# A change to a kernel

A Trainium2 kernel in raw Bass. Each change is traced through the code before it is run; then its result is given, and at the end why.

## The inputs

From the reference program:

~~~python
D_MODEL = 1024
BATCH = 1
SEQ = 256
DEPTH = 2
DEC_BATCH = 1
DEC_SEQ = 32
PAST_LEN = 128
CHUNK = 64
EPS = 1e-6
ROPE_THETA = 10000.0
NEG = -1e30
A_HEADS = 8
A_KV_HEADS = 2
A_GROUP = A_HEADS // A_KV_HEADS
A_HEAD_DIM = 64
WINDOW = 128
WIN_CHUNKS = WINDOW // CHUNK
A_SCALE = A_HEAD_DIM ** -0.5
B_HEADS = 8
B_NOPE = 64
B_ROPE = 32
B_V = 64
B_QK = B_NOPE + B_ROPE
Q_LORA = 256
KV_LORA = 128
B_SCALE = B_QK ** -0.5
Q_BLOCK = 128
MIX_WIDTH = A_HEADS * A_HEAD_DIM + B_HEADS * B_V
S0 = A_HEADS * A_HEAD_DIM
S1 = S0 + A_KV_HEADS * A_HEAD_DIM
S2 = S1 + A_KV_HEADS * A_HEAD_DIM
S3 = S2 + Q_LORA
S4 = S3 + KV_LORA
IN_WIDTH = S4 + B_ROPE
D_FF = 2816
N_EXPERTS = 8
TOP_K = 2
N_DENSE = (DEPTH + 1) // 2
N_MOE = DEPTH // 2
kernel_name = 'hybrid_swa_sink_mla_streaming_step'
~~~

The reference program's inputs, by name, type and shape:

~~~text
x_prompt: float32 [1, 256, 1024]
x_sample: float32 [1, 32, 1024]
cache_swa_k: float32 [2, 1, 128, 2, 64]
cache_swa_v: float32 [2, 1, 128, 2, 64]
cache_mla_ckv: float32 [2, 1, 128, 128]
cache_mla_krope: float32 [2, 1, 128, 32]
ln_attn: float32 [2, 1024]
w_in: float32 [2, 1024, 1184]
a_q_norm: float32 [2, 64]
a_k_norm: float32 [2, 64]
a_sinks: float32 [2, 8]
b_cq_norm: float32 [2, 256]
b_w_uq: float32 [2, 256, 768]
b_ckv_norm: float32 [2, 128]
b_w_ukv: float32 [2, 128, 1024]
b_qn_norm: float32 [2, 64]
b_qr_norm: float32 [2, 32]
b_kn_norm: float32 [2, 64]
b_kr_norm: float32 [2, 32]
w_o: float32 [2, 1024, 1024]
ln_ffn: float32 [2, 1024]
ffn_w_gate: float32 [1, 1024, 2816]
ffn_w_up: float32 [1, 1024, 2816]
ffn_w_down: float32 [1, 2816, 1024]
moe_router: float32 [1, 1024, 8]
moe_w_gate: float32 [1, 8, 1024, 2816]
moe_w_up: float32 [1, 8, 1024, 2816]
moe_w_down: float32 [1, 8, 2816, 1024]
~~~

## The kernel

This version passes the check below. Parts that the changes do not touch are left out, as marked.

~~~python
from contextlib import ExitStack
import concourse.bass as bass
from concourse import mybir
F32 = mybir.dt.float32
F32R = mybir.dt.float32r
I32 = mybir.dt.int32
U32 = mybir.dt.uint32
ALU = mybir.AluOpType
ACT = mybir.ActivationFunctionType
AX_X = mybir.AxisListType.X
P = 128
D = 1024
KD = D // P
SEQ, DEC = 256, 32
TOK = SEQ + DEC
ROWS = [P, P, DEC]
TOFF = [0, P, 2 * P]
CHUNK, WINDOW = 64, 128
HEADS, KVH, HD = 8, 2, 64
GRP = HEADS // KVH
NOPE, ROPE, VD, QK = 64, 32, 64, 96
# ... lines 22 to 24 left out
IN_W = S4 + ROPE
DFF = 2816
FT = DFF // P
# ... lines 28 to 32 left out
KOFF = [0, 128, 256, 384]
# ... lines 34 to 36 left out
KEYS_OF = [(0, 1), (0, 2), (2, 4)]
GRAN = DEC
MAIN = P // GRAN - 1
SLOTS = MAIN * GRAN
ROUNDS = (TOK + SLOTS - 1) // SLOTS
NJ = NE * ROUNDS
CW = 1024
# ... lines 44 to 51 stand in the diff
DW = 2 * P
DCH = DFF // DW
RING = 6
DENSE_PAIRS = 3
MOE_RING = 12
SLOT_W = 2048
ABSENT = 1000.0
CONST = {}
_at = 0
for _name, _w in (("ident", P), ("upper", P), ("ones", P), ("iota", P), ("c64", 2 * HD), ("s64", 2 * HD),
# ... lines 62 to 140 left out
DENSE = [(m, i) for i in range(DCH) for m in ("gate", "up")] + [("down", c, g) for c in range(2) for g in range(6)]
# ... lines 142 to 151 left out
def expert_plan():
    order = []
    for c in range(CHUNKS + 1):
        if c == 2:
            order += [("down", 0, h) for h in range(4)]
        if c < CHUNKS:
            order += [(m, c, h) for m in ("gate", "up") for h in range(4)]
    return order + [("down", c, h) for c in (1, 2) for h in range(4)]
def ffn_jobs():
    jobs = [(m, i) for i in range(DCH) for m in ("gate", "up")]
# ... lines 162 to 165 left out
def build(nc, a, out, consts):
# ... lines 167 to 176 left out
    before = {}
# ... lines 178 to 191 left out
    place.update({key: ("bank", n) for b in BANKED for n, key in enumerate(b)})
# ... lines 193 to 200 left out
    with ExitStack() as ctx:
        def sb(name, shape, dt=F32):
            return ctx.enter_context(nc.sbuf_tensor(name, shape, dt))
        def sem(name):
            return ctx.enter_context(nc.semaphore(name))
# ... lines 206 to 238 left out
        XN, HT = 0, 3 * D
# ... lines 240 to 254 left out
        carve = Carve(PHASE)
# ... lines 256 to 285 left out
        carve = Carve(PHASE + 2 * SLOT_W * DENSE_PAIRS)
# ... lines 287 to 292 left out
        xg = at("xg", HT, [P, KD, SLOTS])
# ... lines 294 to 297 left out
        carve = Carve(PHASE + 16384, 64)
        cnt = carve("cnt", 16)
        pick = carve("pick", 3, SLOTS, dt=F32R)
        next_gate = carve("next_gate", 3)
        slot_gate = carve("slot_gate", 1)
        next_row = carve("next_row", 1, dt=U32)
# ... lines 304 to 311 stand in the diff
        carve = Carve(PHASE + 24320, 64)
        xT1 = carve("xT1", KD, P)
        ln_wide = yT[:, :, :, :].rearrange("p a b c -> p (a b c)")[:, 0:D]
        route = Carve(attention_end)
        assert route.at >= carve.at
        everything = route("routing", 640 - 16)
        lg, mx8, idf, oh1, oh2, goh, gtmp = (everything[:, 32 * i:32 * i + 3 * NE].rearrange("p (t e) -> p t e", t=3) for i in range(7))
        both = everything[:, 96:160].rearrange("p (j x) -> p j x", j=2)
        dlt = everything[:, 224:236].rearrange("p (t x) -> p t x", t=3)
        gate, possel = (everything[:, c0:c0 + 3 * (NJ + 1)].rearrange("p (t x) -> p t x", t=3) for c0 in (240, 320))
# ... lines 322 to 326 left out
        ps = ctx.enter_context(nc.psum_tensor("ps", [P, 8, 512], F32))
# ... lines 328 to 340 left out
        unit_used = sem("unit_used")
# ... lines 342 to 392 left out
        table_out = sem("table_out")
# ... lines 394 to 404 left out
        xg_high = sem("xg_high")
# ... lines 406 to 408 left out
        row_halves = sem("row_halves")
        xn_high = sem("xn_high")
        xn_split = sem("xn_split")
        gathered = sem("gathered")
        rows_out = sem("rows_out")
        xgT_half = sem("xgT_half")
# ... lines 415 to 423 stand in the diff
        row_split = sem("row_split")
        sums_in = sem("sums_in")
        sel_ready = sem("sel_ready")
        y_half = sem("y_half")
        y_high = sem("y_high")
        y_low = sem("y_low")
# ... lines 430 to 440 left out
        def found(key):
# ... lines 442 to 444 left out
            if family == "bank":
                return bank_full, bank_out, key[3], n + 1, key[3], 1
            return ffn_full, ffn_out, n % 4, n // 4 + 1, 2 * (n % 4), 2
        def pair(key, rows=P):
            *_, b, n = found(key)
            return ps[0:rows, b:b + n, :].rearrange("p a b -> p (a b)")
        def slot(key, n, w):
            s = slot_of[key]
            return ring[:, s, 0:n * w].rearrange("p (n w) -> p n w", n=n)
        def w_ukv(l, half):
            key, at_ = ((("in", l, 2, 0), KD * (IN_W - 1024)), (("uq", l), 2 * HEADS * QK))[half]
# ... lines 456 to 473 stand in the diff
        def wait_out(eng, key):
            _, emptied, i, n, *_ = found(key)
            eng.wait_ge(emptied[i], n)
        def wait_room(eng, key):
            _, emptied, i, n, *_ = found(key)
            if n > 1:
# ... lines 480 to 504 left out
        for n, key in enumerate(DENSE):
            if key[0] != "down":
# ... lines 507 to 519 left out
        def dense_size(key):
            return SLOT_W if key[0] != "down" or key[2] < 5 else SLOT_W // 2
# ... lines 522 to 528 left out
        def _(sp):
            for t in TILES:
                src = a["x_sample"][0] if t == 2 else a["x_prompt"][0, t * P:(t + 1) * P, :]
                sp.dma_start(xres[0:ROWS[t], t, :], src).then_inc(loaded_x[t], 16)
            def source(key):
# ... lines 534 to 540 left out
                if kind in ("gate", "up"):
# ... lines 542 to 560 left out
            for key in plan:
# ... lines 562 to 575 left out
                else:
                    src, n, w = source(key)
                    sp.dma_start(slot(key, n, w), src).then_inc(w_ready[slot_of[key]], 16)
# ... lines 579 to 581 left out
            def load_unit(u, e):
                kind, c, h = EXPERT[u]
                if kind != "down":
                    n, wd = 2, WIDTH[c]
                    src = a["moe_w_" + kind][0, bass.ds(e, 1)].rearrange("o (k p) n -> p (o k) n", p=P)[:, 2 * h:2 * h + 2, CW * c:CW * c + wd]
                else:
                    n, wd = KUNIT[c][h], D
                    k0 = CW // P * c + sum(KUNIT[c][0:h])
                    src = a["moe_w_down"][0].rearrange("e (k p) n -> p (e k) n", p=P)[:, bass.ds(e * FT + k0, n), :]
                sp.dma_start(unit_at(u)[:, 0:n * wd].rearrange("p (n w) -> p n w", n=n), src).then_inc(unit_in[u % MOE_RING], 16)
# ... lines 592 to 620 left out
        def _(pool):
# ... lines 622 to 637 left out
            for l in range(DEPTH):
# ... lines 639 to 668 left out
                def rope_part(i):
# ... lines 670 to 678 left out
                    dst = qkb[0:r, i % 2, :].rearrange("p (h w) -> p h w", h=HEADS)
                    pool.tensor_copy(dst[:, :, NOPE:QK], bh(own, HEADS)).then_inc(rope_ready, 1)
# ... lines 681 to 712 left out
                pool.tensor_tensor(tick[:, i:i + 1], C("ident")[:, 0:1], C("ident")[:, 0:1], ALU.mult)
# ... lines 714 to 720 left out
            pool.wait_ge(table_out, 1)
# ... lines 722 to 727 left out
            with pool.Fori(0, last) as j:
                pool.wait_ge(table_out, j + 2)
# ... lines 730 to 751 left out
        def _(act):
# ... lines 753 to 758 left out
            def split_hi(src, n, hi, size):
                A(hi[:, 0:size], src[:, 0:size], ACT.Copy).then_inc(hi_ready, 1)
# ... lines 761 to 789 left out
            for l in range(DEPTH):
                for step in ACT_ORDER[l]:
# ... lines 792 to 851 left out
                    elif kind == "tqbe":
# ... lines 853 to 855 left out
                        v = ps[:, 1, 0:3 * P].rearrange("p (i c) -> p i c", c=P)
                        A(ckvT[:, k0:k0 + P], v[:, 2, :], ACT.Copy)
                        A(cqT[:, :, TOFF[t]:TOFF[t] + P], v[:, 0:2, :], ACT.Copy).then_inc(latent_out, 1)
                    elif kind == "isq":
# ... lines 860 to 869 left out
                        else:
# ... lines 871 to 873 left out
                            A(vb[0:r, t, :].rearrange("p (h c) -> p h c", h=HEADS), kv[:, :, NOPE:NOPE + VD], ACT.Copy).then_inc(vb_ready, 1)
# ... lines 875 to 882 left out
                    elif kind == "tie":
# ... lines 884 to 888 left out
                        dst = qTb[0:QK, :, TOFF[t]:TOFF[t] + r] if what == "q" else kTb[0:QK, :, KOFF[t]:KOFF[t] + r]
                        if what == "q":
                            act.wait_ge(gain_set, 1)
                            free(A(dst, v, ACT.Copy, scale=gain_q[0:QK, l:l + 1]), ("titem", l, i))
                        else:
                            free(A(dst, v, ACT.Copy), ("titem", l, i))
                    elif kind == "e":
# ... lines 896 to 899 left out
                        if t == 2:
                            n, w = KVH, P + DEC
                            src = pair(("s", l, g))
                        else:
                            n, w = (HEADS, P) if t == 0 else (4, 2 * P)
                            src = sp_[:, b, :]
                        if typ == "a":
                            A(es[:, g % 4, 0:n], dsk[:, g % 4, 0:n], ACT.Exp)
                        for h in range(n):
                            c0 = 512 * h if t == 2 else w * h
                            ins = A(sp_[:, b, w * h:w * h + w], src[:, c0:c0 + w], ACT.Exp, bias=nb[:, g % 4, h:h + 1],
# ... lines 911 to 915 left out
                    elif kind == "pe":
# ... lines 917 to 922 left out
                        if t < 2:
                            free(A(pT[:, b, :], pair(key), ACT.Copy), key)
                        else:
                            v = pair(key).rearrange("p (g k c) -> p g k c", g=4, k=2)[:, 0:KVH]
                            dst = pT[:, b, :].rearrange("p (g k c) -> p g k c", g=4, k=2)[:, 0:KVH]
                            A(dst[:, :, 0, :], v[:, :, 0, :], ACT.Copy)
                            free(A(dst[0:DEC, :, 1, :], v[0:DEC, :, 1, :], ACT.Copy), key)
                    elif kind == "oe":
# ... lines 931 to 934 left out
                        free(A(hT[:, k0:k0 + n, TOFF[t]:TOFF[t] + P], pair(key)[:, 0:P * n].rearrange("p (k c) -> p k c", k=n), ACT.Copy), key)
                    elif kind == "toe":
# ... lines 937 to 939 left out
                        free(A(hT[:, :, TOFF[t]:TOFF[t] + ROWS[t]], v, ACT.Copy), ("to", l, t))
                    elif kind == "th":
# ... lines 942 to 944 left out
                        if t == 1:
                            for k0 in (0, 4):
# ... lines 947 to 950 left out
                                A(hT_hi[:, k0:k0 + 4, P:2 * P], hT[:, k0:k0 + 4, P:2 * P], ACT.Copy).then_inc(tok_hi, 1)
                            continue
                        wait_out(act, ("hf", 0, t))
                        A(hT_hi[:, :, TOFF[t]:TOFF[t] + ROWS[t]], hT[:, :, TOFF[t]:TOFF[t] + ROWS[t]], ACT.Copy).then_inc(tok_hi, 1)
                    elif kind == "xh":
# ... lines 956 to 959 left out
                        A(xn_hi[0:r, t, :], xn[0:r, t, :], ACT.Copy).then_inc(xn_high, 1)
# ... lines 961 to 979 left out
                if l == 0:
                    def activations(i):
                        b = i % 2
                        wait_full(act, ("gate", i))
                        if i >= 2:
                            wait_out(act, ("up", i - 2))
                        g = pair(("gate", i)).rearrange("p (f c) -> p f c", f=2)[:, :, 0:TOK]
                        free(A(sg[:, b, :, :], g, ACT.Silu), ("gate", i))
                    def act_high(i):
                        wait_out(act, ("up", i))
                        A(aT_hi[:, 2 * i:2 * i + 2, :], aa[:, i % 2, :, :], ACT.Copy).then_inc(dense_hi, 1)
                    def down_out(c):
                        for h in range(2):
# ... lines 993 to 996 left out
                            free(A(yT[:, h, :, :], v, ACT.Copy), ("dn", c, h))
                    for n in range(DENSE_PAIRS, ND):
# ... lines 999 to 1002 left out
                        if n == DENSE.index(("down", 0, 5)) + DENSE_PAIRS:
# ... lines 1004 to 1008 left out
            A(xn_hi[:, 1, 0:512], xn[:, 1, 0:512], ACT.Copy).then_inc(xn_high, 1)
# ... lines 1010 to 1012 left out
            A(xn_hi[:, 1, 512:D], xn[:, 1, 512:D], ACT.Copy).then_inc(xn_high, 1)
            act.dma_start(xs_rows[TOFF[1]:TOFF[1] + P, :], xn[:, 1, :]).then_inc(scaled_saved, 16)
            A(warm[:, 1:2], warm[:, 0:1], ACT.Copy).then_inc(y_taken, 1)
            for half in range(2):
                act.wait_ge(gathered, half + 1)
                A(xr[0:SLOTS, 512 * half:512 * half + 512], ps[0:SLOTS, 4 + half, :], ACT.Copy).then_inc(rows_out, 1)
            def tokens_first_half(count, b):
                A(xg[:, 0:4, :], ps[:, b, :].rearrange("p (k c) -> p k c", c=P)[:, :, 0:SLOTS], ACT.Copy).then_inc(xg_high, 1)
            act.wait_ge(xgT_half, 1)
            tokens_first_half(1, 2)
            act.wait_ge(plan_ready, 1)
            more = act.value_load(nround[0:1, 0:1], min_val=0, max_val=ROUNDS - 1)
            def expert(j, final):
                A(warm[:, 0:1], warm[:, 0:1], ACT.Silu)
                def silu(c):
# ... lines 1028 to 1039 stand in the diff
                    for g in range(MAIN):
                        ins = A(y_out[GRAN * g:GRAN * g + GRAN, D_LANE:D], wide(6)[SLOTS:P, D_TAIL * g:D_TAIL * g + D_TAIL], ACT.Copy)
                    ins.then_inc(y_tail, 1)
                    A(y_out[0:SLOTS, 0:D_LANE], wide(6)[0:SLOTS, 0:D_LANE], ACT.Copy, scale=slot_gate[0:SLOTS, 0:1])
                    act.wait_ge(y_tail, j + 1)
                    A(y_out[0:SLOTS, D_LANE:D], y_out[0:SLOTS, D_LANE:D], ACT.Copy, scale=slot_gate[0:SLOTS, 0:1]).then_inc(y_taken, 1)
                def last_output():
                    act.wait_ge(row_moved, j + 1)
                    act.wait_ge(y_half, 1)
                    A(y_hi[0:SLOTS, 0:512], ps[0:SLOTS, 6, :], ACT.Copy, scale=slot_gate[0:SLOTS, 0:1]).then_inc(y_high, 1)
                    for g in range(MAIN):
                        if D_TAIL * (g + 1) > 512:
                            act.wait_ge(y_half, 2)
                        ins = A(y_out[GRAN * g:GRAN * g + GRAN, D_LANE:D], wide(6)[SLOTS:P, D_TAIL * g:D_TAIL * g + D_TAIL], ACT.Copy)
                    ins.then_inc(y_tail, 1)
                    A(y_hi[0:SLOTS, 512:D_LANE], ps[0:SLOTS, 7, 0:D_LANE - 512], ACT.Copy, scale=slot_gate[0:SLOTS, 0:1]).then_inc(y_high, 1)
# ... lines 1056 to 1069 stand in the diff
                    output()
            last = act.snap(more * NE + (NE - 1))
            with act.Fori(0, last) as j:
                expert(j, False)
            expert(last, True)
        @block.vector
        def _(dve):
# ... lines 1077 to 1085 left out
            def split_lo(src, n_done, hi, lo, size):
                dve.wait_ge(hi_ready, n_done)
                V.tensor_tensor(lo[:, 0:size], src[:, 0:size], hi[:, 0:size].bitcast(F32), ALU.subtract).then_inc(lo_ready, 1)
# ... lines 1089 to 1127 left out
            def rotate(dst, src, name, l, t, heads, t1, t2, perm=False):
                rc, rsn, w = rot[name]
                r, cls, hw = ROWS[t], min(t, 1), w // 2
                x = src.rearrange("p (h w) -> p h w", h=heads) if len(src.shape) == 2 else src
# ... lines 1132 to 1136 left out
                if perm:
                    u = u.rearrange("p (g i) w -> p g i w", g=KVH)
                    v = v.rearrange("p (g i) w -> p g i w", g=KVH)
                    dst = dst.rearrange("p (i g w) -> p g i w", g=KVH, i=GRP)
                    for g in range(KVH):
                        ins = V.tensor_tensor(dst[:, g], u[:, g], v[:, g], ALU.add)
                    return ins
                return V.tensor_tensor(dst, u, v, ALU.add)
# ... lines 1145 to 1150 left out
            def expert_tables():
# ... lines 1152 to 1157 left out
                link(V.tensor_tensor(prow, C("ident"), C("iota"), ALU.mult))
# ... lines 1159 to 1177 left out
            for l in range(DEPTH):
                for step in DVE_ORDER[l]:
# ... lines 1180 to 1186 left out
                    elif kind == "ln":
                        dve.wait_ge(ln_done, 1)
                        V.tensor_copy(ln_cols[:, :], ps[:, 0, 0:4 * KD]).then_inc(ln_evac, 1)
# ... lines 1190 to 1286 left out
                    elif kind == "i2":
# ... lines 1288 to 1296 left out
                        dst = qkb[0:r, i % 2, :].rearrange("p (h w) -> p h w", h=HEADS)
                        if what == "q":
# ... lines 1299 to 1303 left out
                            rotate(dst[:, :, NOPE:QK], rt0[0:r, :], "b_qr_norm", l, t, HEADS, tmp2[:, 0:256], tmp2[:, 256:512]).then_inc(item_ready, 1)
                        else:
                            dve.wait_ge(vb_ready, [n for n, (k_, _) in enumerate(ITEMS) if k_ == "k"].index(i) + 1 + KEYS * l)
                            x = v.rearrange("p (h w) -> p h w", h=HEADS)
                            free(V.tensor_tensor(dst[:, :, 0:NOPE], x[:, :, 0:NOPE], bc(rsi[0:r, 0:8], NOPE), ALU.mult), ("item", l, i))
                    elif kind == "sm":
# ... lines 1310 to 1321 left out
                        else:
                            n, w = (HEADS, P) if t == 0 else (4, 2 * P)
                            src = pair(key).rearrange("p (h c) -> p h c", h=n)
                            dst = sp_[:, b, :].rearrange("p (h c) -> p h c", h=n)
                            free(V.tensor_tensor(dst, src, bh(C("mask0" if t == 0 else "mask1" + typ), n), ALU.add), key)
                            wait_out(dve, key)
                            link(V.reduce_max(mx[:, g % 4, 0:n], dst, AX_X))
# ... lines 1329 to 1396 left out
                if l == 0:
                    dense_lo_part(2)
                    def activations(i):
# ... lines 1400 to 1402 left out
                        wait_out(dve, ("gate", i))
# ... lines 1404 to 1410 left out
                    for n in range(DENSE_PAIRS, ND):
# ... lines 1412 to 1415 left out
                        if n == DENSE.index(("down", 0, 5)) + DENSE_PAIRS:
# ... lines 1417 to 1430 left out
            def row_of(marks_, rows_):
                V.scalar_tensor_tensor(out=next_row[0:SLOTS, :], in0=marks_, scalar=pcol[0:SLOTS, 1:2], in1=rows_,
                                       op0=ALU.add, op1=ALU.max).then_inc(table_out, 1)
# ... lines 1434 to 1446 left out
            def picks(col):
                V.tensor_copy(tag[:, :, 0:1], gate[:, :, col])
                picked(col)
            def table(count):
                dve.wait_ge(table_full, count)
                V.tensor_copy(next_gate[0:SLOTS, :], ps[0:SLOTS, 4, 0:3]).then_inc(gate_out, 1)
                dve.wait_ge(gate_out, count)
                row_of(next_gate[0:SLOTS, 2:3], next_gate[0:SLOTS, 1:2])
            def tokens_second_half(b):
                V.tensor_copy(xg[:, 4:8, :], ps[:, b, :].rearrange("p (k c) -> p k c", c=P)[:, :, 0:SLOTS]).then_inc(xg_ready, 1)
# ... lines 1457 to 1463 left out
            for q in range(ROUNDS):
                ins = V.tensor_tensor(gate[:, :, NE * q:NE * q + NE], goh[:, :, :], gtmp[:, :, :], ALU.add)
# ... lines 1466 to 1468 left out
            dve.wait_ge(table_full, 1)
            V.tensor_copy(next_gate[0:SLOTS, :], ps[0:SLOTS, 7, 0:3]).then_inc(gate_out, 1)
            dve.wait_ge(gate_out, 1)
            row_of(next_gate[0:SLOTS, 2:3], next_gate[0:SLOTS, 1:2])
            dve.wait_ge(plan_ready, 1)
            more = dve.value_load(nround[0:1, 0:1], min_val=0, max_val=ROUNDS - 1)
            def expert(j, final):
# ... lines 1476 to 1501 stand in the diff
            expert(last, True)
            def result_low(n, src, c):
                dve.wait_ge(y_high, n)
                V.scalar_tensor_tensor(out=y_lo[0:SLOTS, c], in0=src, scalar=slot_gate[0:SLOTS, 0:1], in1=y_hi[0:SLOTS, c].bitcast(F32),
                                       op0=ALU.mult, op1=ALU.subtract).then_inc(y_low, 1)
            def result_rows(half):
                c = slice(512 * half, 512 * half + 512)
                dve.wait_ge(rows_full, 2 * half + 1)
                V.tensor_tensor(xres[:, 0:2, c], xres[:, 0:2, c], ps[:, 2 * half:2 * half + 2, :], ALU.add).then_inc(rows_summed, 1)
                dve.wait_ge(rows_full, 2 * half + 2)
                V.tensor_tensor(xres[0:DEC, 2, c], xres[0:DEC, 2, c], ps[0:DEC, 4 + half, :], ALU.add).then_inc(rows_summed, 1)
            result_low(1, ps[0:SLOTS, 6, :], slice(0, 512))
            result_low(2, ps[0:SLOTS, 7, 0:D_LANE - 512], slice(512, D_LANE))
# ... lines 1515 to 1519 left out
        def _(pe):
            mm_ = nc.tensor.matmul
            tr = nc.tensor.transpose
# ... lines 1523 to 1528 left out
            for _ in range(3):
                mm_(ps[:, 1, 0:2 * P], hT[:, 0, 0:P], hT[:, 0, 0:2 * P], start=True, stop=True)
            pe.wait_ge(loaded_i, 16)
            pe.wait_ge(loaded_ln, 32)
            ident = C("ident")
            tr(ps[:, 0, 0:4 * KD], ln_rows[0:4 * KD, :], ident[0:4 * KD, 0:4 * KD]).then_inc(ln_done, 1)
            def busy(v, n, w=2 * P):
                for _ in range(n):
                    mm_(v[:, 0:w], ident, cst[:, 0:w], start=True, stop=True)
            def route(out, rows_T, k, start, stop):
                return mm_(out[:, 0:8 * NE].rearrange("p (c e) -> p c e", c=8), rows_T, bh(wr[:, k, :], 8), start=start, stop=stop)
            def turn(key, src, rows):
                v = pair(key)
                for k in range(KD):
                    ins = tr(v[:, k * P:k * P + rows], src[0:rows, k * P:(k + 1) * P], ident[0:rows, 0:rows])
                full(ins, key)
            def turn_back(key, src_T, src):
                wait_room(pe, key)
                wait_out(pe, src)
                v = pair(key)
                for t in range(3):
                    ins = tr(v[0:ROWS[t], t * P:(t + 1) * P], src_T[:, TOFF[t]:TOFF[t] + ROWS[t]], ident)
                full(ins, key)
            for l in range(DEPTH):
                for step in PE_ORDER[l]:
                    kind, *which = step
                    if step in WAITING[l] and kind in ("p", "o", "s"):
                        wait_out(pe, ("za", l, 1, 0))
                        busy(ps[:, 0, :], WAITING[l][step])
                    if kind == "hf" and l == 1:
# ... lines 1559 to 1565 left out
                        for k in range(4 if t == 1 else KD):
                            ins = tr(pair(key)[:, k * P:k * P + r], xres[0:r, t, k * P:(k + 1) * P], ident[0:r, 0:r])
# ... lines 1568 to 1571 left out
                    elif kind == "hfb":
                        key = ("hf", l, 1)
                        wait_out(pe, ("wo", l, 1, 1))
                        for k in range(4, KD):
                            ins = tr(pair(key)[:, k * P:(k + 1) * P], xres[:, 1, k * P:(k + 1) * P], ident)
                        full(ins, key)
                    elif kind == "h" and l == 1 and which[0] < 2:
# ... lines 1579 to 1583 left out
                        for k in range(KD):
                            if k == 4:
                                wait_out(pe, ("tz", KD - 1))
                            ins = tr(pair(key)[:, k * P:(k + 1) * P], xres[:, t, k * P:(k + 1) * P], ident)
                        full(ins, key)
                    elif kind in ("h", "hf"):
# ... lines 1590 to 1593 left out
                        if kind == "hf" and t == 1:
                            v = pair(key)
                            pe.wait_ge(rows_first, 1)
                            for k in range(KD):
# ... lines 1598 to 1600 left out
                                ins = tr(v[:, k * P:(k + 1) * P], scaled1[:, k * P:(k + 1) * P], ident)
# ... lines 1602 to 1605 left out
                    elif kind == "za" and which[0] == 2:
# ... lines 1607 to 1610 left out
                        for k in range(KD):
                            for j in range(4):
                                wk = ("in", l, j // 2, k // 4)
                                weights(wk)
                                mm_(v[DEC * j:DEC * j + DEC, 0:256], hT[:, k, TOFF[2]:TOK],
# ... lines 1616 to 1618 left out
                        for k in range(KD):
                            ins = mm_(v[0:DEC, 512:512 + IN_W - S3], hT[:, k, TOFF[2]:TOK], slot(wk, 8, IN_W - S3)[:, k, :],
                                      start=(k == 0), stop=(k == KD - 1))
                        full(ins, key)
                    elif kind == "wo" and which[0] == 2:
# ... lines 1624 to 1626 left out
                        for k in range(KD):
                            for j in range(4):
                                wk = ("wo", l, j // 2, k // 4)
                                weights(wk)
                                ins = mm_(pair(key)[DEC * j:DEC * j + DEC, 0:256], hT[:, k, TOFF[2]:TOK],
                                          slot(wk, 4, 512)[:, k % 4, 256 * (j % 2):256 * (j % 2) + 256], start=(k == 0), stop=(k == KD - 1))
                        full(ins, key)
                    elif kind in ("za", "wo"):
# ... lines 1635 to 1648 left out
                        for k in range(4 * q, 4 * q + 4):
                            ins = mm_(pair(key), hT[:, k, TOFF[t]:TOFF[t] + P], slot(wk, 4, 512)[:, k % 4, :],
# ... lines 1651 to 1653 left out
                    elif kind == "zc":
# ... lines 1655 to 1660 left out
                        for k in range(KD):
                            ins = mm_(pair(key)[:, 0:IN_W - S3], hT[:, k, TOFF[t]:TOFF[t] + P], slot(wk, 8, IN_W - S3)[:, k, :],
                                      start=(k == 0), stop=(k == KD - 1))
                        full(ins, key)
                    elif kind == "tc":
# ... lines 1666 to 1673 left out
                        tr(v[:, 0:P], kc[:, l, :], ident)
# ... lines 1675 to 1691 left out
                    elif kind == "tqb":
# ... lines 1693 to 1698 left out
                        tr(ps[:, 1, 2 * P:3 * P], ckv[:, t, :], ident).then_inc(latent_full, 1)
# ... lines 1700 to 1796 left out
                    elif kind in ("o", "ob"):
# ... lines 1798 to 1815 left out
                        if t < 2:
                            heads = heads_of(g)
                            per_kv = len(heads) // KVH
                            for i in range(per_kv):
                                for k, kt in enumerate(kts):
                                    for kv in range(KVH):
                                        n = per_kv * kv + i
                                        c0 = P * (len(kts) * n + k)
                                        ins = mm_(v[HD * kv:HD * kv + HD, P * i:P * i + P], value(kt, heads[n]), pT[:, b, c0:c0 + P],
                                                  start=(k == 0), stop=(k == len(kts) - 1))
                        else:
                            probs = pT[:, b, :].rearrange("p (g k c) -> p g k c", g=4, k=2)
                            halved = ("ob", g) in PE_ORDER[l]
                            for kv in (which_half,) if halved else range(KVH):
                                o = v[:, HD * kv:HD * kv + HD] if kv == 0 else v[:, 512:512 + HD]
                                for h4 in range(1 if typ == "a" else GRP):
                                    c0, n = (0, P) if typ == "a" else (DEC * h4, DEC)
                                    for k, kt in enumerate(kts):
                                        ins = mm_(o[c0:c0 + n], probs[0:KROWS[kt], kv, k, c0:c0 + n], value(kt, GRP * kv + h4),
# ... lines 1835 to 1854 left out
                    elif kind == "rob":
                        key = ("ro", l, 1)
                        busy(ps[:, 0, :], 1, 4 * P)
# ... lines 1858 to 1861 left out
                    elif kind == "to":
# ... lines 1863 to 1870 left out
                        for y in range(2):
                            ins = tr(pair(key)[:, P * y:P * y + P], xn[:, 2, P * y:P * y + P], ident)
                        full(ins, key)
                if l == 0:
                    wait_tile(pe, l, 0)
                    wait_tile(pe, l, 1)
                    busy(pair(("gate", 0)), 3)
                    pe.wait_ge(tok_ready, 3)
                    for n, (kind, i, *rest) in enumerate(DENSE):
                        hi, lo = w_hi[n % DENSE_PAIRS], w_lo[n % DENSE_PAIRS]
                        if kind != "down":
# ... lines 1882 to 1885 left out
                            for f in range(2):
                                for k in range(KD):
                                    if (n, f, k) == (0, 0, 4):
                                        pe.wait_ge(tok_ready, 4)
                                    for m, (w, x) in enumerate(((hi, hT_hi), (hi, hT_lo), (lo, hT_hi))):
                                        ins = mm_(pair(key)[:, 512 * f:512 * f + TOK], w[:, k, f * P:(f + 1) * P], x[:, k, :],
# ... lines 1892 to 1902 left out
                        for k in range(last + 1):
                            for d in range(4):
                                for m, (w, x) in enumerate(((hi, aT_hi), (hi, aT_lo), (lo, aT_hi))):
                                    kk = 4 * g + k
                                    ins = mm_(pair(("dn", i, d // 2))[:, 512 * (d % 2):512 * (d % 2) + TOK], w[:, k, d * P:(d + 1) * P],
# ... lines 1908 to 1919 left out
            for n, t in enumerate(found_first):
                if n == 2:
                    busy(ps[:, 0, :], 1, 3 * P)
                pe.wait_ge(members, n + 1)
                r = ROWS[t]
                for kind, name in enumerate(("upper", "ones")):
                    ins = mm_(pair(key)[:, 0:32], C(name, r), marked(t, kind)[0:r, :], start=(n == 0 and kind == 0),
                              stop=(n == 2 and kind == 1))
            full(ins, key)
            def table(count):
                pe.wait_ge(pick_ready, count)
                for t in range(3):
                    ins = mm_(ps[0:SLOTS, 4, 0:3], pick[:, t, :].bitcast(F32), tag[:, t, :], start=(t == 0), stop=(t == 2))
                ins.then_inc(table_full, 1)
            def turn_rows(count):
                pe.wait_ge(xr_full, 16 * (count - 1))
                for k in range(KD):
                    ins = tr(ps[:, 4 + k // 4, (k % 4) * P:(k % 4) * P + SLOTS], xr[0:SLOTS, k * P:(k + 1) * P], ident[0:SLOTS, 0:SLOTS])
                ins.then_inc(xgT_full, 1)
            busy(ps[:, 0, :], 1, 4 * P)
            pe.wait_ge(pick_ready, 1)
            for half in range(2):
                c = slice(512 * half, 512 * half + 512)
                for part, rows, split in ((0, xn_hi, xn_high), (1, xn_lo, xn_split)):
                    pe.wait_ge(split, 3 + half)
                    for t in TILES:
                        r = ROWS[t]
                        ins = mm_(ps[0:SLOTS, 4 + half, :], pick[0:r, t, :], rows[0:r, t, c], start=(part == 0 and t == TILES[0]),
                                  stop=(part == 1 and t == TILES[-1]))
                ins.then_inc(gathered, 1)
            for half in range(2):
                pe.wait_ge(rows_out, half + 1)
                for k in range(4):
                    ins = tr(ps[:, 2 + half, k * P:k * P + SLOTS], xr[0:SLOTS, 512 * half + k * P:512 * half + (k + 1) * P], ident[0:SLOTS, 0:SLOTS])
                ins.then_inc((xgT_half, xgT_full)[half], 1)
            pe.wait_ge(gates_set, 1)
            for t in range(3):
                ins = mm_(ps[0:SLOTS, 7, 0:3], pick[:, t, :].bitcast(F32), tag[:, t, :], start=(t == 0), stop=(t == 2))
# ... lines 1958 to 1960 left out
            def expert(j, final):
                def wait_unit(u):
                    pe.wait_ge(unit_in[u % MOE_RING], j * MOE_FILLS + 16 * (u // MOE_RING + 1))
                def lanes(b, x, w, main, tail, first, last):
                    for c0 in range(0, main, 512):
                        c1 = min(c0 + 512, main)
                        for g in range(MAIN):
                            ins = mm_(ps[GRAN * g:GRAN * g + GRAN, b + c0 // 512, 0:c1 - c0], x[:, GRAN * g:GRAN * g + GRAN], w[:, c0:c1],
                                      start=first, stop=last)
                        for g in range(MAIN):
                            at_ = tail * g
                            if c0 <= at_ < c1:
                                ins = mm_(ps[SLOTS:P, b + c0 // 512, at_ - c0:at_ - c0 + tail], x[:, GRAN * g:GRAN * g + GRAN],
                                          w[:, main:main + tail], start=(first and at_ == c0),
                                          stop=(last and (g == MAIN - 1 or at_ + tail >= c1)))
                    return ins
                def project(kind, c, h):
# ... lines 1978 to 1995 stand in the diff
                    wait_unit(u)
                    w = unit_at(u)[:, 0:n * D].rearrange("p (k c) -> p k c", k=n)
                    for k in range(n):
                        ins = lanes(6, am[:, c % 2, k0 + k, :], w[:, k, :], D_LANE, D_TAIL, c == 0 and h == 0 and k == 0, u == len(EXPERT) - 1 and k == n - 1)
                    ins.then_inc(unit_used, 1)
                for half in range(2):
                    pe.wait_ge((xg_high, xg_ready)[half], j + 1)
                    project("gate", 0, 2 * half)
                    project("gate", 0, 2 * half + 1)
                for h in range(4):
                    project("up", 0, h)
                if not final:
                    table(j + 2)
# ... lines 2009 to 2017 stand in the diff
                    project("up", 1, h)
                wait_turned(0)
                pe.wait_ge(y_taken, j + 1)
                for h in range(4):
                    down(0, h)
# ... lines 2023 to 2042 stand in the diff
                if not final:
                    for h in range(4):
                        down(2, h)
                    return
                for half in range(2):
                    for h in range(4):
                        u, n, k0 = unit["down", 2, h], KUNIT[2][h], sum(KUNIT[2][0:h])
                        if half == 0:
                            wait_unit(u)
                        w = unit_at(u)[:, 0:n * D].rearrange("p (k c) -> p k c", k=n)
                        for k in range(n):
                            x, last_k = am[:, 0, k0 + k, :], h == 3 and k == n - 1
                            c0, c1 = 512 * half, min(512 * half + 512, D_LANE)
                            for g in range(MAIN):
                                mm_(ps[GRAN * g:GRAN * g + GRAN, 6 + half, 0:c1 - c0], x[:, GRAN * g:GRAN * g + GRAN], w[:, k, c0:c1],
                                    start=False, stop=last_k)
                            for g in range(MAIN):
                                at_ = D_TAIL * g - c0
                                if 0 <= at_ < c1 - c0:
                                    ins = mm_(ps[SLOTS:P, 6 + half, at_:at_ + D_TAIL], x[:, GRAN * g:GRAN * g + GRAN], w[:, k, D_LANE:D],
                                              start=False, stop=(last_k and at_ + D_TAIL == c1 - c0))
# ... lines 2064 to 2069 left out
            for half in range(2):
# ... lines 2071 to 2073 left out
                for t in range(3):
                    mm_(ps[:, banks[t], :], sel[0:SLOTS, t, :], y_hi[0:SLOTS, c], start=True, stop=False)
                pe.wait_ge(y_low, 2 * half + 1)
                for t in range(3):
                    ins = mm_(ps[:, banks[t], :], sel[0:SLOTS, t, :], y_lo[0:SLOTS, c], start=False, stop=True)
# ... lines 2079 to 2087 left out
def shape_constants():
# ... lines 2089 to 2094 left out
    put("ident", np.eye(P))
# ... lines 2096 to 2099 left out
        half = w // 2
# ... lines 2101 to 2134 left out
~~~

## The check

Each version is built for the chip and then run in the instruction-level simulator with its race detector on. The run must end, and the outputs must be finite and agree with the reference within bounds. A version can fail by a data race, a semaphore race, a deadlock, NaN or inf, wrong values, a read of memory that it has not written, or a refusal by the build. The simulator fills memory that was never written with NaN and refuses most reads of bytes that still belong to an earlier tile. The race detector takes semaphore waits and drains, with what follows from them, as order. Queue order serves between TensorE's matmuls and transposes, except in the row-tile case below; on another engine it does not order a compute instruction's write after an earlier compute instruction's read, whatever the distance. It also counts as data races, when nothing orders them, two engines on one PSUM bank and 32-partition quadrant, reads included; two matmuls from different row tiles of one tiling mode into one bank and quadrant; and two Pool instructions in which different Q7 cores both read or both write the same 16 partitions, the cores being counted from each operand's start partition. A wait on an engine's compute instruction covers its earlier compute instructions. Most reads of SBUF or PSUM bytes last written under another tensor's name are refused, padding included.

## Change 1, to the kernel above

~~~diff
--- before.py
+++ after.py
@@ -44,8 +44,8 @@
 CHUNKS = (DFF + CW - 1) // CW
 WIDTH = [min(CW, DFF - CW * c) for c in range(CHUNKS)]
 KUNIT = [[2, 2, 2, 2], [2, 2, 2, 2], [2, 2, 1, 1]]
-TAIL = [w // (MAIN + 1) // P * P for w in WIDTH]
-LANE_W = [w - t for w, t in zip(WIDTH, TAIL)]
+BLOCKS = [w // P for w in WIDTH]
+HALF = P // 2
 D_TAIL = D // (MAIN + 1)
 D_LANE = D - D_TAIL
 SPARE = TOK + P
@@ -304,8 +304,7 @@
         slot_row = carve("slot_row", 1, dt=U32)
         row_at = carve("row_at", 4)
         xr = carve("xr", D)
-        sgm = carve("sgm", max(LANE_W))
-        act_m = carve("act_m", max(LANE_W))
+        sgm = carve("sgm", CW // P, SLOTS)
         am = carve("am", 2, CW // P, SLOTS)
         y_out = carve("y_out", D)
         sel = carve("sel", 3, P, dt=F32R)
@@ -415,9 +414,6 @@
         xg_ready = sem("xg_ready")
         silu_done = sem("silu_done")
         act_done = sem("act_done")
-        aT_full = sem("aT_full")
-        aT_first = sem("aT_first")
-        aT_second = sem("aT_second")
         y_taken = sem("y_taken")
         y_added = sem("y_added")
         y_tail = sem("y_tail")
@@ -456,18 +452,8 @@
             return ring[:, slot_of[key], at_:at_ + 512]
         def wide(b, rows=P):
             return ps[0:rows, b:b + 2, :].rearrange("p a b -> p (a b)")
-        def turned_parts(c, bank):
-            n, m = TAIL[c] // P, LANE_W[c] // P
-            s0, s1 = 4 * bank, min(4 * bank + 4, m)
-            src = ps[:, 4 + bank, :].rearrange("p (s c) -> p s c", c=P)
-            parts = [(am[:, c % 2, s0:s1, :], src[:, 0:s1 - s0, 0:SLOTS])]
-            for i in range(n):
-                gs = [g for g in range(MAIN) if s0 <= n * g + i < s1]
-                if gs:
-                    at_ = n * gs[0] + i - s0
-                    dst = am[:, c % 2, m + i, GRAN * gs[0]:GRAN * (gs[-1] + 1)].rearrange("p (g c) -> p g c", c=GRAN)
-                    parts.append((dst, src[:, at_:at_ + n * (len(gs) - 1) + 1:n, SLOTS:P]))
-            return parts
+        def blocks(b, c):
+            return ps[:, b:b + 2, :].rearrange("p a (s c) -> p (a s) c", c=P)[:, 0:BLOCKS[c], 0:SLOTS]
         def wait_full(eng, key):
             filled, _, i, n, *_ = found(key)
             eng.wait_ge(filled[i], n)
@@ -1028,12 +1014,7 @@
                     act.wait_ge(unit_used, j * len(EXPERT) + (unit["gate", c, 3] + 1))
                     if c:
                         act.wait_ge(act_done, j * CHUNKS + c)
-                    A(sgm[:, 0:LANE_W[c]], wide(0)[:, 0:LANE_W[c]], ACT.Silu).then_inc(silu_done, 1)
-                def turned(c):
-                    act.wait_ge(aT_full, j * CHUNKS + (c + 1))
-                    for dst, src in turned_parts(c, 0):
-                        ins = A(dst, src, ACT.Copy)
-                    ins.then_inc(aT_first, 1)
+                    A(sgm[:, 0:BLOCKS[c], :], blocks(0, c), ACT.Silu).then_inc(silu_done, 1)
                 def output():
                     act.wait_ge(row_moved, j + 1)
                     act.wait_ge(unit_used, j * len(EXPERT) + len(EXPERT))
@@ -1056,14 +1037,11 @@
                     act.wait_ge(y_tail, j + 1)
                     A(y_hi[0:SLOTS, D_LANE:D], y_out[0:SLOTS, D_LANE:D], ACT.Copy, scale=slot_gate[0:SLOTS, 0:1]).then_inc(y_high, 1)
                 silu(0)
-                turned(0)
                 silu(1)
-                turned(1)
                 silu(2)
                 if not final:
                     act.wait_ge(xgT_full, j + 2)
                     tokens_first_half(j + 2, 4)
-                turned(2)
                 if final:
                     last_output()
                 else:
@@ -1476,26 +1454,18 @@
                 def activations(c):
                     dve.wait_ge(silu_done, j * CHUNKS + (c + 1))
                     dve.wait_ge(unit_used, j * len(EXPERT) + (unit["up", c, 3] + 1))
-                    V.tensor_tensor(act_m[:, 0:LANE_W[c]], sgm[:, 0:LANE_W[c]], wide(2)[:, 0:LANE_W[c]], ALU.mult).then_inc(act_done, 1)
-                def turned(c):
-                    dve.wait_ge(aT_full, j * CHUNKS + (c + 1))
-                    for dst, src in turned_parts(c, 1):
-                        ins = V.tensor_copy(dst, src)
-                    ins.then_inc(aT_second, 1)
+                    V.tensor_tensor(am[:, c % 2, 0:BLOCKS[c], :], sgm[:, 0:BLOCKS[c], :], blocks(2, c), ALU.mult).then_inc(act_done, 1)
                 if not final:
                     picks(bass.ds(j + 1, 1))
                 activations(0)
                 if not final:
                     dve.wait_ge(row_moved, j + 1)
                     table(j + 2)
-                turned(0)
                 activations(1)
-                turned(1)
                 activations(2)
                 if not final:
                     dve.wait_ge(xgT_full, j + 2)
                     tokens_second_half(5)
-                turned(2)
             last = dve.snap(more * NE + (NE - 1))
             with dve.Fori(0, last) as j:
                 expert(j, False)
@@ -1978,18 +1948,16 @@
                     u, wd = unit[kind, c, h], WIDTH[c]
                     wait_unit(u)
                     w = unit_at(u)[:, 0:2 * wd].rearrange("p (k c) -> p k c", k=2)
+                    b = 0 if kind == "gate" else 2
                     for k in (2 * h, 2 * h + 1):
-                        ins = lanes(0 if kind == "gate" else 2, xg[:, k, :], w[:, k % 2, :], LANE_W[c], TAIL[c], k == 0, k == KD - 1)
+                        for n in range(BLOCKS[c]):
+                            for half in range(2):
+                                c0 = P * n + HALF * half
+                                ins = mm_(ps[HALF * half:HALF * half + HALF, b + n // 4, P * (n % 4):P * (n % 4) + SLOTS], w[:, k % 2, c0:c0 + HALF],
+                                          xg[:, k, :], start=(k == 0 and n % 4 == 0), stop=(k == KD - 1 and n in (3, BLOCKS[c] - 1)))
                     ins.then_inc(unit_used, 1)
-                def turn_chunk(c):
+                def wait_turned(c):
                     pe.wait_ge(act_done, j * CHUNKS + (c + 1))
-                    for k in range(LANE_W[c] // P):
-                        r = P if k < MAIN * TAIL[c] // P else SLOTS
-                        ins = tr(ps[:, 4 + k // 4, (k % 4) * P:(k % 4) * P + r], act_m[0:r, k * P:(k + 1) * P], ident[0:r, 0:r])
-                    ins.then_inc(aT_full, 1)
-                def wait_turned(c):
-                    pe.wait_ge(aT_first, j * CHUNKS + (c + 1))
-                    pe.wait_ge(aT_second, j * CHUNKS + (c + 1))
                 def down(c, h):
                     u, n = unit["down", c, h], KUNIT[c][h]
                     k0 = sum(KUNIT[c][0:h])
@@ -2009,9 +1977,6 @@
                 pe.wait_ge(silu_done, j * CHUNKS + 1)
                 project("gate", 1, 0)
                 project("gate", 1, 1)
-                if not final:
-                    pe.wait_ge(table_out, j + 2)
-                turn_chunk(0)
                 project("gate", 1, 2)
                 project("gate", 1, 3)
                 for h in range(4):
@@ -2023,20 +1988,16 @@
                 pe.wait_ge(silu_done, j * CHUNKS + 2)
                 project("gate", 2, 0)
                 project("gate", 2, 1)
-                turn_chunk(1)
                 project("gate", 2, 2)
                 project("gate", 2, 3)
                 for h in range(4):
                     project("up", 2, h)
                 wait_turned(1)
                 if not final:
+                    pe.wait_ge(table_out, j + 2)
                     turn_rows(j + 2)
                 down(1, 0)
                 down(1, 1)
-                if not final:
-                    pe.wait_ge(xg_high, j + 2)
-                    pe.wait_ge(xg_ready, j + 2)
-                turn_chunk(2)
                 down(1, 2)
                 down(1, 3)
                 wait_turned(2)
~~~

### Trace

1. Hunks in diff order.
   - Constants: `TAIL` and `LANE_W` go; `BLOCKS` and `HALF` come. `WIDTH` is [1024, 1024, 768], so `BLOCKS` is [8, 8, 6] and `HALF` is 64. `GRAN` 32 gives `MAIN` 3 and `SLOTS` 96.
   - Carve: `sgm` becomes [P, 8, 96]; `act_m` goes.
   - Semaphores `aT_full`, `aT_first` and `aT_second` go.
   - `turned_parts` is replaced by the view `blocks(b, c)` over banks b and b+1.
   - ACT: `silu` works on `blocks(0, c)`; `turned` and its calls go.
   - DVE: `activations` writes `am[:, c % 2]` directly from `sgm` and banks 2 and 3; `turned` goes.
   - PE `project`: weights become stationary and `xg` moving, output at partition halves of banks 0/1 or 2/3. `turn_chunk` goes; `wait_turned` now waits on `act_done`.
   - PE expert body: the two `turn_chunk` calls for chunks 0 and 1 go; `table_out` moves to before `turn_rows`; the `xg_high` and `xg_ready` waits and `turn_chunk(2)` go.

2. Shapes and space. The old `LANE_W` was [768, 768, 640], so old `sgm` was 768 floats; 8 * 96 is also 768. `act_m` frees 3072 bytes, so the carve shrinks. In `blocks`, a bank is 512 floats and splits into 4 blocks of 128, so `(a s)` has the uniform step 128 and merges. For c = 2 it yields [128, 6, 96], matching `sgm[:, 0:6, :]` and `am[:, 0, 0:6, :]`. ScalarE and VectorE may read PSUM, and the multiply has only one PSUM input. These are legal operands.

3. Does the new `project` compute the product with correct accumulation? For k = 0, n = 0, half = 0 the output is `ps[0:64, b, 0:96]` from `w[:, 0, 0:64]` (128 x 64) and `xg[:, 0, :]` (128 x 96). `start` is true, clearing bank b in quadrants 0 and 1. For half = 1 the output is partitions 64 to 127, clearing quadrants 2 and 3. For n = 1 `start` is false: columns 128 to 223 have clear bits and are overwritten. n = 4 opens bank b+1 in the same way. At k = 1 and later all groups add, up to k = 7. The Trainium skill's PSUM page states this zero region as bank by written quadrants, and the idiom of one `first_mm` per bank and quadrant with disjoint columns. The last block of c = 2 is n = 5, which lies in bank b+1. The contraction uses all 128 rows, so no second row tile meets a bank. The values come out right.

4. Does `down` see the expected layout? Block n, partition p holds hidden unit 128n + p by slot. `down` takes `am[:, c % 2, k0 + k, :]` against weight rows in the same k order. For c = 2 the k0 values are 0, 2, 4, 5, with counts 2, 2, 1, 1, all six blocks. Every block read has been written.

5. What did the removed `turn_chunk` carry? Its first line was `pe.wait_ge(act_done, j * CHUNKS + (c + 1))`. For chunk 0 it stood between `project("gate", 1, 1)` and `project("gate", 1, 2)`, ahead of every `project("up", 1, h)`. For chunk 1 it stood ahead of every `project("up", 2, h)`. The reader of the up banks is DVE: `V.tensor_tensor(am[...], sgm[...], blocks(2, c), ALU.mult).then_inc(act_done, 1)`. Question: what now keeps up(1) out of banks 2 and 3 until activations(0) has read them?

6. Run j = 0. PE writes gate 0 in banks 0 and 1, up 0 in banks 2 and 3, and optionally `table(2)`. Then `pe.wait_ge(silu_done, 1)`, four gate(1) projects, then four up(1) projects. The up(1, 0) matmul starts with `ps[0:64, 2, 0:96]` and `start=True`. DVE activations(0) waits for `silu_done` 1 and `unit_used` 8 (units gate 0: 0 to 3, up 0: 4 to 7), then reads banks 2 and 3. Both sides are released by `silu_done` 1, and neither waits for the other. The first PE wait on `act_done` is `wait_turned(0)`, printed after the whole up(1) loop.

7. Could another wait carry it? `silu_done` 1 is incremented by ACT's silu(0), which for c = 0 waits only on `unit_used`. silu(1) waits `act_done` 1, but PE waits `silu_done` 2 only after down(0). `table(2)` waits on `pick_ready`, made by `picks`, ahead of activations(0) on DVE. `wait_unit(12)` waits for `unit_in[0]` at its second fill. That is SP's load of a ring slot whose previous user is PE itself (unit 0). SP's own waits around `load_unit` are left out; the printed load touches only the ring and the unit semaphore. No printed line brings `act_done` to PE before up(1). The 128 gate(1) matmuls between give time, not order. The read of banks 2 and 3 and the overwrite by PE are therefore unordered: a write after read, and the same bank and quadrant from two engines.

8. The same for chunk 1: gate(2) waits `silu_done` 2, which transitively covers `act_done` 1 only. up(2) then writes banks 2 and 3 before `wait_turned(1)`, while activations(1) may be reading them. This is a second instance. Up 0 of the next trip is safe, because `wait_turned(2)` precedes down(2).

9. Are the `am` buffers reused safely? activations(2) overwrites `am[:, 0]`, last read by down(0), units 16 to 19. It waits `unit_used` at 28, after down(0) in PE order; that closes it. activations(0) of the next trip waits for a count past all 36 units of the previous one, covering down(2).

10. `sgm`: silu(1) waits `act_done` 1, and silu(2) waits `act_done` 2. silu(0) of trip j+1 waits for gate 0 units that PE issues after `wait_turned(2)` of trip j, so the DVE read is ordered before it.

11. Moved `table_out`: `turn_rows(2)` overwrites bank 4, whose `table` columns DVE copies before the `row_of` that increments `table_out`. The wait now stands directly before `turn_rows`. The removed `xg_high` and `xg_ready` waits protected banks 4 and 5 from `turn_chunk(2)`, which no longer exists. The next trip waits for both at its start, before its `table`. No cycle appears: DVE's `table` needs PE's `table`, which PE issues after up(0).

12. Weighing. Layout, accumulation and the remaining buffer reuse hold. The missing order in steps 6 and 7 exists in every expert trip, including the first, and the detector counts semaphore order, not elapsed time. Step 8 repeats it later. The likely first failure is a data race on PSUM banks 2 and 3 between PE's up(1) matmuls and DVE's activations(0).

Verdict before the run: it fails with a data race (chance of passing: 4 in 100).

### Result

The version failed with a data race.

~~~text
PsumBankConflict: PSUM bank conflict (core 0): PE WRITE(ps) and the earlier DVE READ(ps) both use PSUM bank 2, partitions 0-31, and nothing orders them: the earlier instruction is DVE instruction #510 and engine PE is only synchronized with DVE instructions through #509.
Prior Instruction I-2983 : DVE TensorTensor wait:S[unit_used]>=R[DVE_tmp_2980] out=[dt.float32@am_122_set:[[1536, 128], [1, 768]]] in=[dt.float32@sgm_121_set:[[768, 128], [1, 768]], dt.float32@ps_set+1024:[[4096, 128], [128, 8], [1, 96]]] op=AluOpType.mult  update:S[act_done]++1
Current Instruction I-6579 :  PE Matmult wait:S[unit_in0]>=R[PE_tmp_6576] out=[dt.float32@ps_set+1024:[[4096, 64], [1, 96]]] in=[dt.float32@xg_108_set:[[768, 128], [1, 96]], dt.float32@ring_set+8192:[[12288, 128], [1, 64]]] start_tensor_calc=True stop_tensor_calc=False tile_size=(128, 64) tile_position=(0, 0) 
~~~

## Trying a fix

Steps 5 to 7 found this fault. Unit_in0 fits unit 12, up(1, 0), whose I-6579 writes bank 2 while PE is synchronized through #509; I-2983, DVE #510, is activations(0). Step 8 gives its chunk 1 twin. A repair must bring act_done to PE before each up loop, so both wait_turned calls move ahead.

~~~diff
--- before.py
+++ after.py
@@ -1980,7 +1980,7 @@
                 project("gate", 1, 2)
                 project("gate", 1, 3)
+                wait_turned(0)
                 for h in range(4):
                     project("up", 1, h)
-                wait_turned(0)
                 pe.wait_ge(y_taken, j + 1)
                 for h in range(4):
@@ -1991,7 +1991,7 @@
                 project("gate", 2, 2)
                 project("gate", 2, 3)
+                wait_turned(1)
                 for h in range(4):
                     project("up", 2, h)
-                wait_turned(1)
                 if not final:
                     pe.wait_ge(table_out, j + 2)
~~~

The counts j * CHUNKS + 1 and + 2 put both reads of banks 2 and 3 before the next up projection. Those reads need only units and silu results already issued, and table(j + 2) precedes the first wait, so no cycle appears. The down calls keep their cover. The main risk is a hidden second fault: the shorter carve shifts am, y_out and sel by 3072 bytes against left-out overlays. A pass is much more probable. Chance of passing: 85 in 100.

The patched version passed the check.

The patch cures the fault: the run shows no remaining race, deadlock or shifted-carve fault in the simulator; the patched version was not run on a chip. No run tested the second hunk alone. PE gives up running ahead into up 1 and up 2, an overlap that shared banks forbid. The forecast's "need only units and silu results" is false: `dve.wait_ge(row_moved, j + 1)` and `table(j + 2)` also precede activations(1) unless final.

## Why change 1 failed

The deciding rule is in both the message and the Trainium skill's PSUM page: accesses of two engines to one bank and quadrant must be ordered. Before the change, the `act_done` wait that opened `turn_chunk` supplied it, for chunk 0 and for chunk 1. That page measures a `PSUM_COLLISION` error and wrong reads, and the matmul would also replace unread sums, so the results on a chip can be wrong.

The trace in hindsight. The verdict was right, and by the real cause. Steps 5 to 7 decided it, and they hold: the wait lost with `turn_chunk(0)`, then the search for another wait that could carry `act_done` to PE. The recount agrees: 8 units before activations(0), 128 gate 1 matmuls between, 36 units per expert. Step 7 rested partly on SP's left-out waits and on `picked`, whose body is left out; the message settles both for this pair. Step 8's second instance, up 2 against activations(1), follows from the printed waits, provided that no left-out wait of SP carries `act_done`, but no run showed it alone, since the check stopped at the first; the patched version closes it with `wait_turned(1)` before up 2.

To carry over. When a block such as a transpose is removed from one engine's stream, list the waits inside it, and check for each buffer or PSUM bank that engine uses next whether a remaining wait covers the other engine's last conflicting access to it.
